# A change to a kernel

A Trainium2 kernel in Tile. Each change is traced through the code before it is run; then its result is given, and at the end why.

## The inputs

From the reference program:

~~~python
D_MODEL = 1024
BATCH = 1
SEQ = 128
DEPTH = 2
DEC_BATCH = 1
DEC_SEQ = 1024
PAST_LEN = 128
GRID_W = 64
ROPE_BASE = 10000.0
EPS = 1e-6
BLK = 128
WINDOW = 128
NEG_INF = -1e30
N_AB = (DEPTH + 1) // 2
N_C = DEPTH // 2
A_HEADS = 8
A_KV_HEADS = 2
A_GROUP = A_HEADS // A_KV_HEADS
A_HEAD_DIM = 64
A_WIDTH = A_HEADS * A_HEAD_DIM
A_KV_WIDTH = A_KV_HEADS * A_HEAD_DIM
A_SCALE = A_HEAD_DIM ** -0.5
SSD_HEADS = 16
SSD_HEAD_DIM = 64
SSD_INNER = SSD_HEADS * SSD_HEAD_DIM
SSD_GROUPS = 2
SSD_STATE = 64
CONV_K = 5
CONV_CH = SSD_INNER + 2 * SSD_GROUPS * SSD_STATE
CHUNK = 128
AB_IN = 2 * A_WIDTH + 2 * A_KV_WIDTH + SSD_INNER + CONV_CH + 2 * SSD_HEADS
AB_OUT_IN = A_WIDTH + SSD_INNER
MLA_HEADS = 16
MLA_NOPE = 64
MLA_ROPE = 32
MLA_V = 64
Q_LORA = 256
KV_LORA = 128
MLA_WIDTH = MLA_HEADS * MLA_V
MLA_IN = Q_LORA + KV_LORA + MLA_ROPE + MLA_WIDTH
MLA_SCALE = (MLA_NOPE + MLA_ROPE) ** -0.5
kernel_name = "hybrid_swa_ssd_mla_prefix_dit_step"
~~~

The reference program's inputs, by name, type and shape:

~~~text
x_prompt: float32 [1, 128, 1024]
x_sample: float32 [1, 1024, 1024]
cache_a_k: float32 [1, 1, 128, 2, 64]
cache_a_v: float32 [1, 1, 128, 2, 64]
state_ssd_fwd: float32 [1, 1, 16, 64, 64]
state_ssd_bwd: float32 [1, 1, 16, 64, 64]
cache_mla_ckv: float32 [1, 1, 128, 128]
cache_mla_kpe: float32 [1, 1, 128, 32]
c: float32 [1, 1024]
c_ctx: float32 [1024]
ada_w: float32 [2, 1024, 3072]
ada_b: float32 [2, 3072]
norm_w: float32 [2, 1024]
ab_w_in: float32 [1, 1024, 3616]
ab_sink: float32 [1, 8]
ab_conv_w: float32 [1, 5, 1280]
ab_conv_b: float32 [1, 1280]
ab_dt_bias: float32 [1, 2, 16]
ab_a_log: float32 [1, 2, 16]
ab_d_skip: float32 [1, 16]
ab_gnorm_w: float32 [1, 1024]
ab_w_out: float32 [1, 1536, 1024]
mla_w_in: float32 [1, 1024, 1440]
mla_q_norm_w: float32 [1, 256]
mla_kv_norm_w: float32 [1, 128]
mla_w_uq: float32 [1, 256, 1536]
mla_w_ukv: float32 [1, 128, 2048]
mla_w_out: float32 [1, 1024, 1024]
final_norm_w: float32 [1024]
~~~

## The kernel

This version passes the check below. Parts that the changes do not touch are left out, as marked.

~~~python
import math
from contextlib import ExitStack
from functools import partial
from itertools import chain, cycle
import numpy as np
import concourse.bass as bass
import concourse.tile as tile
from concourse import mybir
from concourse._compat import with_exitstack
F32 = mybir.dt.float32
F32R = mybir.dt.float32r
AF = mybir.ActivationFunctionType
# ... lines 13 to 15 left out
DRAM = bass.MemoryType.DRAM
D = 1024
NL = 1024
NP = 128
T = NL + NP
NT = T // 128
# ... lines 22 to 28 stand in the diff
GRID_W = 64
ROPE_BASE = 10000.0
SCALE_A = 64 ** -0.5
SCALE_M = 96 ** -0.5
def rope_tables(dim):
    row = np.repeat(np.arange(NL // GRID_W), GRID_W).astype(np.float32)
    col = np.tile(np.arange(GRID_W), NL // GRID_W).astype(np.float32)
    nf = dim // 4
    inv = (np.float32(1.0) / (np.float32(ROPE_BASE) ** (np.arange(nf, dtype=np.float32) / np.float32(nf)))).astype(np.float32)
# ... lines 38 to 40 left out
    sign = np.concatenate([-np.ones(nf), np.ones(nf)] * 2).astype(np.float32)
    cos = np.ones((T, dim), np.float32)
    sin = np.zeros((T, dim), np.float32)
# ... lines 44 to 46 left out
def shape_constants():
    i = np.arange(128)
    ident = np.eye(128, dtype=np.float32)
    upper = (i[:, None] <= i[None, :]).astype(np.float32)
    lower = (i[:, None] >= i[None, :]).astype(np.float32)
    after = (i[:, None] > i[None, :]).astype(np.float32)
    before = (i[:, None] < i[None, :]).astype(np.float32)
    tri = np.stack([upper, lower, after, before, np.ones((128, 128), np.float32)], axis=1)
    c0, s0 = rope_tables(64)
# ... lines 56 to 70 left out
class Segment:
    def __init__(self, name, cols):
        self.name, self.cols, self.free = name, cols, [(0, cols)]
        self.tile = self.dtype = None
    def take(self, n, right):
        n = (n + 7) // 8 * 8
        spans = [f for f in self.free if f[1] - f[0] >= n]
        if not spans:
            return None
        f = spans[-1] if right else spans[0]
        at = f[1] - n if right else f[0]
        self.free.remove(f)
        self.free += [x for x in ((f[0], at), (at + n, f[1])) if x[0] < x[1]]
        self.free.sort()
        return self, at, at + n
    def give(self, a, b):
        out = []
        for a, b in sorted(self.free + [(a, b)]):
            if out and out[-1][1] == a:
                out[-1] = (out[-1][0], b)
            else:
# ... lines 92 to 101 stand in the diff
        s = self.segs[name]
        assert s.free == [(0, s.cols)], (name, s.free)
        if s.dtype != dtype:
# ... lines 105 to 111 stand in the diff
                if got:
                    return got
        assert False, (n, dtype, at, {k: v.free for k, v in self.segs.items()})
class Space:
    def __init__(self, mem, right=False):
        self.mem, self.right, self.rings = mem, right, {}
    def tile(self, shape, dtype, tag=None, name=None, bufs=1, at=None):
        n = int(np.prod(shape[1:]))
        key = tag or name
        if key not in self.rings:
            self.rings[key] = [[self.mem.take(n, dtype, at, self.right) for _ in range(bufs)], 0]
        spans, turn = self.rings[key]
        self.rings[key][1] += 1
        s, a, b = spans[turn % len(spans)]
        assert n <= b - a, key
        v = s.tile[0:shape[0], a:a + n]
        if dtype != s.dtype:
            v = v.bitcast(dtype)
        if len(shape) > 2:
            d = "abcde"[:len(shape) - 1]
            v = v.rearrange(f"p ({' '.join(d)}) -> p {' '.join(d)}", **dict(zip(d[1:], shape[2:])))
        return v
    def reserve(self, key, n, bufs, at=None, dtype=F32):
        assert key not in self.rings, key
        self.rings[key] = [[self.mem.take(n, dtype, at, self.right) for _ in range(bufs)], 0]
    def widen(self, *keys):
# ... lines 138 to 144 stand in the diff
            assert turn % len(spans) == turn % (len(spans) - 1) == 0
            s, a, b = spans.pop()
            s.give(a, b)
    def drop(self, *keys):
        for k in keys:
            for s, a, b in self.rings.pop(k)[0]:
                s.give(a, b)
    def close(self):
        self.drop(*list(self.rings))
    def __enter__(self):
        return self
    def __exit__(self, *a):
        self.close()
class Steps:
    def __init__(self):
        self.now, self.due, self.last = 0, {}, {}
    def after(self, n, f, *a):
        self.due.setdefault(self.now + n, []).append(partial(f, *a))
    def behind(self, n, f, *a):
        self.last.setdefault(self.now + n, []).append(partial(f, *a))
    def tick(self):
        self.now += 1
        for due in (self.due, self.last):
            for f in due.pop(self.now, ()):
# ... lines 169 to 172 left out
def bcast_rows(ap, n):
    return ap.unsqueeze(0).broadcast_to([n] + list(ap.shape))
@with_exitstack
def hybrid_trunk(ctx: ExitStack, tc: tile.TileContext, I, O, dbg=None, stage=99):
    nc = tc.nc
    pe, act, dve, pool, dma = nc.tensor, nc.scalar, nc.vector, nc.gpsimd, nc.sync
# ... lines 179 to 185 stand in the diff
        return t
    def scratch(name, shape):
        return dr.tile(shape, F32, tag=name, name=name)
    def psum(tag, name):
        return ps.tile([128, 512], F32, tag=tag, name=name, bufs=2)
    def split(hi, lo, src, scale=None, lo_eng=None):
        lo_eng = lo_eng or dve
        if scale is None:
            act.copy(hi, src)
# ... lines 195 to 198 left out
    def mm3(out, ah, al, bh, bl, first, last):
        pe.matmul(out, ah, bh, start=first, stop=False)
        pe.matmul(out, ah, bl, start=False, stop=False)
        pe.matmul(out, al, bh, start=False, stop=last)
    ident = const("ident", [128, 128], I["k_ident"])
    sels = {n: const(f"sel{n}", [n + 1, 2], I["k_sel"][4 - n:5]) for n in (2, 4)}
    vecs = cp.tile([128, 96], F32, tag="vecs", name="vecs")
    shift = cp.tile([128, 2, KT, 2], F32, tag="shift", name="shift")
    scl = cp.tile([128, 2, KT, 2], F32, tag="scl", name="scl")
    cond32 = cp.tile([128, KT, 2], F32, tag="cond32", name="cond32")
    condT = cp.tile([128, KT, 4], F32R, tag="condT", name="condT")
    dts = cp.tile([128, NT, 32], F32, tag="dts", name="dts")
    normw = vecs[:, 0:16].rearrange("p (l k) -> p l k", l=2)
    gate_d = scratch("gate_d", [2, 2, D])
    qs_d = scratch("qs_d", [NT, 2, 128, 512])
    qm_d = scratch("qm_d", [NT, 2, 65, 512])
    es_d = scratch("es_d", [NT, 8, 128])
    den_d = scratch("den_d", [NT, 8, 128])
    rd_d = scratch("rd_d", [NT, 8, 128])
# ... lines 218 to 224 stand in the diff
    cum_d = scratch("cum_d", [W16, 2, 128])
    H_d = scratch("H_d", [NLT, 128, D])
    x1_d = scratch("x1_d", [T, D])
    h1_d = scratch("h1_d", [KT, 128, T])
    g1_d = scratch("g1_d", [KT, 128, T])
    o1_d = scratch("o1_d", [KT, 128, T])
# ... lines 231 to 237 stand in the diff
        raw = raw.rearrange("p (k n) -> p k n", k=shape[1])
        dma.dma_start(raw, src)
        return raw
    def slab(src, c0, n=256, scale=None, rows=(0, KT), sp=None, bufs=2, lo_eng=None):
        k0, k1 = rows
        sp = sp or wp
        wh = sp.tile([128, k1 - k0, n], F32R, tag="wh", name="wh", bufs=bufs)
        wl = sp.tile([128, k1 - k0, n], F32R, tag="wl", name="wl", bufs=bufs)
        v = src.rearrange("(k p) n -> p k n", p=128)
        kc = 512 // n
        for k in range(0, k1 - k0, kc):
            raw = raw_block([128, kc, n], v[:, k0 + k:k0 + k + kc, c0:c0 + n])
            split(wh[:, k:k + kc], wl[:, k:k + kc], raw, scale, lo_eng)
        return wh, wl
    def condition():
        with Space(mem) as p:
# ... lines 254 to 256 left out
            th = p.tile([16, 128], F32, name="th")
            act.activation(th, cin, AF.Tanh, scale=0.5)
# ... lines 259 to 261 left out
            full = cond32
            dve.tensor_scalar(full, pt[:, 0:16].rearrange("p (j k) -> p k j", j=2), 0.5, None, ALU.mult)
            split(condT[:, :, 0:2], condT[:, :, 2:4], full)
# ... lines 265 to 272 left out
            pt = psum("tr", "pt")
            pe.transpose(pt[:, 0:96], vrow, ident[0:96, 0:96])
            dve.tensor_copy(vecs, pt[:, 0:96])
            dve.tensor_scalar(vecs[:, 16:76], vecs[:, 16:76], 0.5, None, ALU.mult)
    def modulation(sp, l, j, parts):
        c0 = j * 256
        n = 4 if parts else 2
        rows = cp.tile([5, 256], F32, tag="rows", name="rows", bufs=2)[0:n + 1]
        dma.dma_start(rows[n:n + 1], I["ada_b"][l:l + 1, c0:c0 + 256])
# ... lines 282 to 291 stand in the diff
                    raw = raw_block([128, 2, 256], v[:, k:k + 2, c0:c0 + 256], sp)
                pe.matmul(acc[0:2, 0:256], cond32[:, k], raw[:, k % 2], start=(k == 0), stop=(k == KT - 1))
        act.copy(rows[0:n], acc[0:n, 0:256])
        sel = sels[n]
        cg, ks = j // 4, slice((j % 4) * 2, (j % 4) * 2 + 2)
        if cg < 2:
            pt = psum("tr", "pt")
            for k in range(2):
                pe.matmul(pt[:, 2 * k:2 * k + 2], rows[:, k * 128:(k + 1) * 128], sel, start=True, stop=True)
# ... lines 301 to 303 left out
            else:
                dve.scalar_tensor_tensor(scl[:, l, ks], pv, 1.0, normw[:, l, ks].unsqueeze(2).broadcast_to([128, 2, 2]), ALU.add, ALU.mult)
        else:
            pt = psum("tr", "pt")
            pe.matmul(pt[0:2, 0:256], sel, rows, start=True, stop=True)
            gs = cp.tile([2, 256], F32, tag="gs", name="gs", bufs=1)
            act.copy(gs, pt[0:2, 0:256])
            dma.dma_start(gate_d[l, :, c0 - 2 * D:c0 - 2 * D + 256], gs)
    later = [(0, 8 + j) for j in range(4)] + [(1, j) for j in range(12)]
    def some_modulation(sp, n=1):
        for _ in range(n):
            if later:
                modulation(sp, *later.pop(0), True)
    def rstd_of(p, ssq, n, width):
        r = p.tile([128, width], F32, tag="rstd", name="rstd", bufs=4)
        pool.tensor_scalar(r, ssq, 1.0 / n, EPS, ALU.mult, ALU.add)
        half = p.tile([128, width], F32, tag="rhalf", name="rhalf", bufs=4)
# ... lines 321 to 328 left out
    def weave(main, n_main, aux, n_aux):
        done = 0
        for i, _ in enumerate(main):
            while done < n_aux and done * n_main < n_aux * (i + 1):
                next(aux, None)
                done += 1
        for _ in aux:
            pass
# ... lines 337 to 339 left out
    def transposed(sp, name):
        return [[sp.tile([128, KT, CH], F32R, name=f"{name}{i}{c}") for i in range(2)] for c in range(NCH)]
    condition()
    hp = Space(mem, right=True)
    hT = transposed(hp, "h")
    with Space(mem) as p:
        xh = p.tile([128, NT, D], F32, name="xh", at="G")
        for t in range(NT):
# ... lines 348 to 351 left out
            ssq = p.tile([128, 1], F32, tag="ssq", name="ssq", bufs=4)
# ... lines 353 to 370 left out
    w0 = I["ab_w_in"][0]
    NB = NT + 1
    CACHE = NT
# ... lines 374 to 381 left out
        acc = psum("mm", "acc")
# ... lines 383 to 386 left out
    with Space(mem) as p:
# ... lines 388 to 395 left out
        def rope_tok(p, out, src, t, heads, bufs=2):
# ... lines 397 to 425 left out
        with Space(mem) as wk:
# ... lines 427 to 431 left out
            wh = wk.tile([128, KT, 288], F32R, name="wkvh")
            wl = wk.tile([128, KT, 288], F32R, name="wkvl")
# ... lines 434 to 457 left out
        def query_tile(qp, kv, t, w):
# ... lines 459 to 477 left out
            else:
# ... lines 479 to 481 left out
                for j in range(4):
# ... lines 483 to 485 left out
                    junk = qp.tile([128, 512], F32, tag="junk", name="junk", bufs=2)
# ... lines 487 to 500 left out
            act.copy(erow, pt[0:4, 128:256])
            dma.dma_start(qm_d[t, kv, 64].rearrange("(h n) -> h n", h=4), mrow.bitcast(F32))
            dma.dma_start(es_d[t, kv * 4:kv * 4 + 4], erow)
        def zproj(zp, w):
            for q in range(4):
                for t in range(NT):
                    acc = tok_proj(t, w, 256)
                    th = zp.tile([128, 256], F32, tag="zth", name="zth", bufs=3)
                    act.activation(th, acc, AF.Tanh)
                    dve.scalar_tensor_tensor(th, th, 1.0, acc, ALU.add, ALU.mult)
                    dma.dma_start(z_d[t * 128:(t + 1) * 128, q * 256:(q + 1) * 256], th)
                    if t == 6 and q < 3:
                        wn = zw(q + 1)
                    yield
                w = wn
        with Space(mem) as qp:
            wp.widen("wh", "wl")
            weave(queries(qp, wq), 18, zproj(qp, wz), 36)
        wp.narrow("wh", "wl")
    if stage <= 2:
# ... lines 521 to 531 stand in the diff
        tri = p.tile([128, 5, 128], F32, name="tri")
        dma.dma_start(tri, I["k_tri"])
        alog = p.tile([128, 32], F32, name="alog")
        dma.dma_start(alog, bcast_rows(I["ab_a_log"].rearrange("o a h -> (o a h)"), 128))
        act.activation(alog, alog, AF.Exp)
# ... lines 537 to 544 left out
        dve.tensor_scalar(sv, e, 2.0, None, ALU.add)
# ... lines 546 to 549 left out
        for n in (13, 11, 9, 7, 5, 3):
            dve.scalar_tensor_tensor(po, po, 1.0 / n, s2, ALU.add, ALU.mult)
# ... lines 552 to 588 left out
    def fm_proj(w, b, hT, c):
        acc = psum("mm", "acc")
        ws = slice(b * 128, (b + 1) * 128)
        for k in range(KT):
            mm3(acc[:, 0:CH], w[0][:, k, ws], w[1][:, k, ws], hT[c][0][:, k], hT[c][1][:, k], k == 0, k == KT - 1)
        return acc[:, 0:CH]
    def silu_of(sp, acc):
        th = sp.tile([128, CH], F32, tag="gth", name="gth", bufs=2)
# ... lines 597 to 599 left out
    def attention0(p):
# ... lines 601 to 604 left out
        for t in range(NT):
            tok = slice(t * 128, (t + 1) * 128)
            for kv in range(2):
# ... lines 608 to 611 left out
                if t == NLT:
                    blocks = [(t, None)]
                else:
                    blocks = [(t, None), (CACHE, None)]
# ... lines 616 to 620 left out
                for n, (kb, msk) in enumerate(blocks):
# ... lines 622 to 627 left out
                    ph = p.tile([128, 512], F32R, tag="ph", name="ph", bufs=2)
                    pl = p.tile([128, 512], F32R, tag="pl", name="pl", bufs=1)
                    act.activation(pf, sc, AF.Exp, scale=SCALE_A)
                    act.activation(ph, sc, AF.Exp, scale=SCALE_A)
                    (pool if n % 2 else dve).tensor_tensor(pl, pf, ph.bitcast(F32), ALU.subtract)
                    vh = VH[:, kb, kv]
                    pe.matmul(acc[0:65], vh, ph, start=(n == 0), stop=False)
                    pe.matmul(acc[0:64], VL[:, kb, kv], ph, start=False, stop=False)
                    pe.matmul(acc[0:65], vh, pl, start=False, stop=(n == len(blocks) - 1))
                o = p.tile([65, 512], F32, tag="o", name="o", bufs=2)
                act.copy(o, acc[0:65])
                dma.dma_start(den_d[t, kv * 4:kv * 4 + 4].rearrange("(o h) n -> o (h n)", o=1), o[64:65])
                ov = o[0:64].rearrange("p (pr par n) -> p par pr n", pr=2, par=2)
                for par in range(2):
                    dma.dma_start(o_d[kv * 2:kv * 2 + 2, par * 64:(par + 1) * 64, tok].rearrange("k p n -> p k n"), ov[:, par])
                yield
            dn = p.tile([64, 16], F32, tag="dn", name="dn", bufs=2)
            en = p.tile([64, 16], F32, tag="en", name="en", bufs=2)
            flat = lambda a: a[t].rearrange("s n -> (s n)").rearrange("(p c) -> p c", c=16)
            dma.dma_start(dn, flat(den_d))
            dma.dma_start(en, flat(es_d))
            dve.tensor_tensor(dn, dn, en, ALU.add)
# ... lines 650 to 655 stand in the diff
        pool.memset(ub[:, 0:2], 0.0)
        pool.memset(ub[:, NL + 2:NL + 4], 0.0)
        pool.memset(ub[:, T + 4:T + 6], 0.0)
        def evac(c, acc):
            if c < 2:
                act.copy(ub[:, 2 + c * CH:2 + (c + 1) * CH], acc)
            else:
# ... lines 663 to 668 stand in the diff
            if n < 4:
                ws.append(slab(w0, 2304 + order[n + 1] * 256))
# ... lines 671 to 676 stand in the diff
                tap = lambda j: vecs[:, 16 + j * 10 + fb:17 + j * 10 + fb]
                act.activation(u, ub[:, 0:W], AF.Identity, scale=tap(0), bias=vecs[:, 66 + fb:67 + fb])
                for j in range(1, 5):
                    dve.scalar_tensor_tensor(u, ub[:, j:j + W], tap(j), u, ALU.mult, ALU.add)
                act.activation(th, u, AF.Tanh)
                dve.scalar_tensor_tensor(th, th, 1.0, u, ALU.add, ALU.mult)
                at = lambda t: (t * 128 if t < NLT else NL + 2)
                if fb >= 8:
# ... lines 685 to 691 stand in the diff
                            pe.transpose(pt[:, i * 128:(i + 1) * 128], th[:, at(t0 + i):at(t0 + i) + 128], ident)
# ... lines 693 to 708 stand in the diff
            if next(cv, StopIteration) is StopIteration and all(done):
                break
        p.close()
        for tag in ("ot", "rb", "gth"):
            p4.reserve(tag, CH, 1 if tag == "rb" else 2, "F")
    kvp.close()
    if stage <= 3:
# ... lines 716 to 721 stand in the diff
    wo_todo = [(k, q) for q in range(2) for k in range(12)]
    def out_weights(n):
        for k, q in wo_todo[:n]:
            wh = op5.tile([128, 512], F32R, name=f"woh{k}{q}")
            wl = op5.tile([128, 512], F32R, name=f"wol{k}{q}")
            raw = raw_block([128, 1, 512], wo[k * 128:(k + 1) * 128, q * 512:(q + 1) * 512].unsqueeze(1))
            split(wh, wl, raw[:, 0], vecs[:, 72 + k:73 + k] if k >= 4 else None)
            wos[k, q] = wh, wl
        del wo_todo[:n]
    def gates0(p):
        ws = [slab(w0, 768 + j * 256, scale=0.5) for j in range(2)]
        for c in range(NCH):
            cols = slice(c * CH, (c + 1) * CH)
            for b in range(4):
                ot = p.tile([128, CH], F32, tag="ot", name="ot", bufs=2)
                rb = p.tile([128, 3, 128], F32, tag="rb", name="rb", bufs=1)
                dma.dma_start(ot, o_d[b, :, cols])
                for par in range(2):
                    dma.dma_start(rb[par * 64:(par + 1) * 64], bcast_rows(rd_d[c * 3:c * 3 + 3, b * 2 + par], 64))
                pool.tensor_tensor(ot, ot, rb.rearrange("p t n -> p (t n)"), ALU.mult)
                th = silu_of(p, fm_proj(ws[b // 2], b % 2, hT, c))
                dve.tensor_tensor(th, th, ot, ALU.mult)
                dma.dma_start(a_d[b, :, cols], th)
                yield
            hp.drop(f"h0{c}", f"h1{c}")
# ... lines 747 to 776 stand in the diff
            if c < NLT:
                for d in range(2):
                    off = psum("pre", "off")
                    ds = slice(d * 64, (d + 1) * 64)
                    pe.matmul(off, BC[ds, 1, g], H[ds, cs], start=True, stop=True)
                    t = p.tile([128, 512], F32, tag="rt", name="off", bufs=2)
                    dve.tensor_tensor(heads(t), heads(off), ex[:, d, c * 16 + g * 8:c * 16 + g * 8 + 8].unsqueeze(2).broadcast_to([128, 8, 64]), ALU.mult)
                    pool.tensor_tensor(y[:, cs], y[:, cs], t, ALU.add)
# ... lines 785 to 791 stand in the diff
                    pool.affine_select(cu[:, :, d], cu[:, :, d], [[0, 4], [s, 128]], ALU.is_ge, NEG, base=0, channel_multiplier=-s)
                    for j in range(4):
                        act.activation(cu[:, j, d], cu[:, j, d], AF.Exp, bias=nb[:, d, h0 + j:h0 + j + 1])
                m = cu[:, :, 0]
                dve.tensor_tensor(m, m, cu[:, :, 1], ALU.add)
                dve.tensor_tensor(m, m, G[:, g].unsqueeze(1).broadcast_to([128, 4, 128]), ALU.mult)
                for j in range(4):
                    hc = (u * 4 + j) * 64
                    pe.matmul(acc[:, hc:hc + 64], m[:, j], xs[:, g * 512 + hc:g * 512 + hc + 64], start=(u == 0 and j == 0), stop=(u == 1 and j == 3))
# ... lines 801 to 808 stand in the diff
        for q in range(2):
            pt = psum("tr", "pt")
            for j in range(4):
# ... lines 812 to 902 stand in the diff
    def norm_T(p, l, cond, xh, tok):
        for q in range(2):
# ... lines 905 to 911 stand in the diff
            dma.dma_start(h1_d[q * 4:q * 4 + 4, :, tok].rearrange("k p n -> p k n"), full)
    def residual(p, half, acc, x, gate):
        cs = slice(half * 512, (half + 1) * 512)
        tmp = p.tile([128, 512], F32, tag="rt", name="rt", bufs=2)
        dve.tensor_tensor(tmp, acc, gate[:, cs], ALU.mult)
        pool.tensor_tensor(x[:, cs], x[:, cs], tmp, ALU.add)
    def load_gate(p, l, cond):
        g = p.tile([128, D], F32, tag="gate", name="gate", bufs=1)
        dma.dma_start(g, bcast_rows(gate_d[l, cond], 128))
        return g
    def project_out(p, sp, t, sT, gate):
        tok = slice(t * 128, (t + 1) * 128)
        at = sp.tile([128, 2, 4, 128], F32R, tag="at", name="at", bufs=2)
        raw = p.tile([128, 4, 128], F32, tag="ar", name="ar", bufs=2)
        dma.dma_start(raw, a_d[:, :, tok].rearrange("k p n -> p k n"))
        split(at[:, 0], at[:, 1], raw)
        x = p.tile([128, D], F32, tag="x", name="x", bufs=2)
        dma.dma_start(x, I["x_sample"][0, tok] if t < NLT else I["x_prompt"][0])
        for q in range(2):
            acc = psum("mm", "acc")
            for k in range(12):
                h, l = (at[:, 0, k], at[:, 1, k]) if k < 4 else (sT[:, 0, k - 4], sT[:, 1, k - 4])
                mm3(acc, h, l, *wos[k, q], k == 0, k == 11)
            residual(p, q, acc, x, gate)
        dma.dma_start(x1_d[tok], x)
        ssq = p.tile([128, 1], F32, tag="ssq", name="ssq", bufs=4)
        xn = p.tile([128, D], F32, tag="xn", name="xn", bufs=1)
        act.activation(xn, x, AF.Square, accum_out=ssq)
# ... lines 940 to 949 stand in the diff
            if c is not None:
                sT = sTs[c] if c in sTs else scan_out(p, op5, c)
            if prev is not None:
                project_out(p, op5, prev[0], prev[1], gate)
                if prev[0] == NLT:
                    gate = load_gate(p, 0, 0)
            prev = (c, sT)
    lp.close()
    if stage <= 5:
        dbg("X", x1_d, h1_d)
        return
    mem.set("G", F32R)
    w1 = I["mla_w_in"][0]
    op5.drop(*[f"wo{h}{k}0" for h in "hl" for k in range(12)])
    wms = [Space(mem) for _ in range(4)]
    wm = [slab(w1, 0, 416, rows=(2 * i, 2 * i + 2), sp=wms[i], bufs=1) for i in range(4)]
    op5.close()
    cqp = Space(mem)
    cqh = cqp.tile([128, 2, T], F32R, name="cqh", at="R")
    cql = cqp.tile([128, 2, T], F32R, name="cql", at="R")
# ... lines 970 to 975 left out
    with Space(mem) as p:
        order = [NLT] + list(range(NLT))
# ... lines 978 to 999 left out
        for t in order:
            tok = slice(t * 128, (t + 1) * 128)
# ... lines 1002 to 1006 left out
            for k in range(KT):
                wh, wl = wm[k // 2]
                mm3(acc[:, 0:416], hh[:, k], hl[:, k], wh[:, k % 2], wl[:, k % 2], k == 0, k == KT - 1)
            sq = p.tile([128, 256], F32, tag="sq", name="sq", bufs=2)
            ssq = p.tile([128, 2], F32, tag="ssq", name="ssq", bufs=3)
# ... lines 1012 to 1033 left out
        for sp in wms:
# ... lines 1035 to 1049 left out
    NKT = NK // 128
    KCH = ((0, 512), (512, 512), (1024, 256))
    NSET = 4
    p7, p7a = Space(mem), Space(mem, right=True)
    AK, BK, AQ, BQ = [], [], [], []
    for i in range(NSET):
        AK.append(p7.tile([97, NK], F32R, name=f"AK{i}"))
        BK.append(p7.tile([96, NK], F32R, name=f"BK{i}"))
        AQ.append(p7.tile([97, T], F32R, name=f"AQ{i}"))
        BQ.append(p7.tile([96, T], F32R, name=f"BQ{i}"))
# ... lines 1060 to 1068 left out
    after = steps.after
# ... lines 1070 to 1075 left out
    def until(n):
        t = steps.now + n
        while steps.now < t:
            yield "wait"
    def quad_weights(Q):
        hs = slice(Q * 4, Q * 4 + 4)
# ... lines 1082 to 1087 left out
            raw = p7a.tile([128, 512], F32, tag=("th", "tl")[k], name="wqr")[:, 0:384].rearrange("p (h d) -> p h d", h=4)
# ... lines 1089 to 1103 left out
        after(3, split, kh.rearrange(v, h=4), kl.rearrange(v, h=4), kr.rearrange("p h (a d) -> p h a d", a=2))
# ... lines 1105 to 1111 left out
        acc = spare("acc")
# ... lines 1113 to 1115 left out
    def quad_rope(Q):
        qh, ql, _, _ = quads[Q][0]
# ... lines 1118 to 1132 left out
    def quad_values(Q):
        kh, kl = quads[Q][0][2:]
        tiles = quads[Q][2]
        for pr in range(2):
            tiles.append(p7.tile([128, NKT, 2, 128], F32R, tag="vv", name="vv", bufs=3, at="G"))
# ... lines 1138 to 1145 left out
    def place(Q, pr, acc, dh, dl, cols):
        for a in range(2):
            s, rows = (4 * Q + 2 * pr + a) % NSET, slice(a * 64, (a + 1) * 64)
# ... lines 1149 to 1152 left out
        acc = spare("acc")
# ... lines 1154 to 1160 left out
    def operands(pair):
# ... lines 1162 to 1166 left out
        qh, ql, _, _ = quads[Q][0]
# ... lines 1168 to 1171 left out
    def head_max(h):
# ... lines 1173 to 1188 left out
        for t0, n in ((0, 4), (4, 4), (NLT, 1)):
            pm = p7.tile([128, 4, 3], F32, tag="pm", name="pm", bufs=3)
            spans = [(NL + 128, 128)] if t0 == NLT else [(c * CH, CH) for c in range(3)]
# ... lines 1192 to 1201 left out
    def head_main(h, op, chunks=CHUNKS):
        s, a = h % NSET, h % 2
        for q0, n, kts in chunks:
# ... lines 1205 to 1207 left out
            first = None
            for i, kt in enumerate(kts):
# ... lines 1210 to 1218 left out
                ph = p7.tile([128, 512], F32R, tag="ph", name="ph", bufs=3)[:, 0:n]
# ... lines 1220 to 1240 left out
                first = pf
# ... lines 1242 to 1278 left out
    def final_weights():
        for q in range(2):
            for k in range(KT):
                wh = p8.tile([128, 512], F32R, name=f"w8h{q}{k}")
                wl = p8.tile([128, 512], F32R, name=f"w8l{q}{k}")
# ... lines 1284 to 1294 left out
    def spread(n_main, *aux):
        done = [0] * len(aux)
        for i in range(n_main):
            for k, (g, n) in enumerate(aux):
                while done[k] * n_main < n * (i + 1) and taken.count(steps.now) < 3 and next(g, None) != "wait":
                    done[k] += 1
            yield
        for g, _ in aux:
# ... lines 1303 to 1306 left out
        for _ in stream:
            steps.tick()
    p8 = Space(mem, right=True)
    for pair in range(8):
# ... lines 1311 to 1313 left out
        if pair < 7:
            late.append((head_max(2 * pair + 2), NMAX))
            Q = pair // 2 + 1
# ... lines 1317 to 1341 left out
    with Space(mem) as p:
        for t in range(NT):
            tok = slice(t * 128, (t + 1) * 128)
# ... lines 1345 to 1358 left out
            ssq = p.tile([128, 1], F32, tag="ssq", name="ssq", bufs=4)
# ... lines 1360 to 1372 left out
def kernel(**inputs):
# ... lines 1374 to 1376 left out
    arrays, I, O = {}, {}, {}
    named = {name: np.ascontiguousarray(inputs[name]) for name in _INS}
    named.update(shape_constants())
    for name, a in named.items():
        a = np.ascontiguousarray(a)
        arrays[f"in_{name}_dram"] = a
        I[name] = nc.dram_tensor(f"in_{name}_dram", a.shape, mybir.dt.from_np(a.dtype), kind="ExternalInput").ap()
    for i, (name, shape) in enumerate(_OUTS):
        O[name] = nc.dram_tensor(f"out_{i}_dram", shape, F32, kind="ExternalOutput").ap()
# ... lines 1386 to 1389 left out
~~~

## The check

Each version is built for the chip and then run in the instruction-level simulator with its race detector on. The run must end, and the outputs must be finite and agree with the reference within bounds. A version can fail by a data race, a semaphore race, a deadlock, NaN or inf, wrong values, a read of memory that it has not written, or a refusal by the build. The simulator fills memory that was never written with NaN and refuses most reads of bytes that still belong to an earlier tile. Tile gives a tile its slot at its first write; tiles of one tag take their slots in the order in which the code first writes them, while other ready work may be reordered; a deadlock over slots is found when the kernel is built.

## Change 1, to the kernel above

~~~diff
--- before.py
+++ after.py
@@ -22,7 +22,7 @@
 NLT = NL // 128
 KT = D // 128
 CH = 384
-R_COLS, G_COLS, F_COLS = 31232, 11168, 9400
+R_COLS, S_COLS, G_COLS, F_COLS = 29184, 2304, 11168, 9144
 NCH = T // CH
 EPS = 1e-6
 NEG = -1e30
@@ -92,10 +92,11 @@
                 out.append((a, b))
         self.free = out
 class Memory:
-    def __init__(self, pool, R, G, F):
+    def __init__(self, pool, R, S, G, F):
         self.pool = pool
-        self.segs = {n: Segment(n, c) for n, c in (("R", R), ("G", G), ("F", F))}
+        self.segs = {n: Segment(n, c) for n, c in (("R", R), ("S", S), ("G", G), ("F", F))}
         self.set("R", F32R)
+        self.set("S", F32R)
         self.set("G", F32)
         self.set("F", F32)
     def set(self, name, dtype):
@@ -105,7 +106,7 @@
             s.dtype = dtype
             s.tile = self.pool.tile([128, s.cols], dtype, tag=f"arena{name}", name=f"arena{name}")
     def take(self, n, dtype, at, right):
-        for name in at or ("RGF" if dtype == F32R else "FGR"):
+        for name in at or ("RSGF" if dtype == F32R else "FSGR"):
             s = self.segs[name]
             if at or s.dtype == dtype:
                 got = s.take(n, right)
@@ -138,7 +139,7 @@
         for k in keys:
             spans = self.rings[k][0]
             s, a, b = spans[0]
-            spans.append(self.mem.take(b - a, None, s.name, self.right))
+            spans.append(self.mem.take(b - a, s.dtype, None, self.right))
     def narrow(self, *keys):
         for k in keys:
             spans, turn = self.rings[k]
@@ -179,7 +180,7 @@
     cp = ctx.enter_context(tc.tile_pool(name="const", bufs=1))
     ps = ctx.enter_context(tc.tile_pool(name="ps", bufs=2, space=PSUM))
     dr = ctx.enter_context(tc.tile_pool(name="scratch", bufs=1, space=DRAM))
-    mem = Memory(cp, R_COLS, G_COLS, F_COLS)
+    mem = Memory(cp, R_COLS, S_COLS, G_COLS, F_COLS)
     def const(name, shape, src, dtype=F32):
         t = cp.tile(shape, dtype, tag=name, name=name)
         dma.dma_start(t, src)
@@ -218,7 +219,6 @@
     o_d = scratch("o_d", [4, 128, T])
     a_d = scratch("a_d", [4, 128, T])
     xs_d = scratch("xs_d", [T, D])
-    bt_d = scratch("bt_d", [T, 128])
     bc_d = scratch("bc_d", [2, 128, T])
     z_d = scratch("z_d", [T, D])
     W16 = NT * 16
@@ -231,7 +231,7 @@
     rd1_d = scratch("rd1_d", [16, T])
     NK = NL + 2 * 128
     kp_d = scratch("kp_d", [2, 32, NK])
-    WRB, NG = 4, 7
+    WRB = 4
     wp = Space(mem)
     def raw_block(shape, src, sp=None):
         raw = (sp or wp).tile([128, 512], F32, tag="wr", name="wr", bufs=WRB if sp else 3, at="F")[:, 0:int(np.prod(shape[1:]))]
@@ -282,10 +282,11 @@
         acc = psum("tr", "acc")
         v = I["ada_w"][l].rearrange("(k p) n -> p k n", p=128)
         if parts:
-            wh, wl = slab(I["ada_w"][l], c0, sp=sp, bufs=1)
             for k in range(KT):
-                pe.matmul(acc[0:4, 0:256], condT[:, k], wh[:, k], start=(k == 0), stop=False)
-                pe.matmul(acc[0:4, 0:256], condT[:, k], wl[:, k], start=False, stop=(k == KT - 1))
+                if k % 2 == 0:
+                    wh, wl = slab(I["ada_w"][l], c0, rows=(k, k + 2), sp=sp, bufs=2)
+                pe.matmul(acc[0:4, 0:256], condT[:, k], wh[:, k % 2], start=(k == 0), stop=False)
+                pe.matmul(acc[0:4, 0:256], condT[:, k], wl[:, k % 2], start=False, stop=(k == KT - 1))
         else:
             for k in range(KT):
                 if k % 2 == 0:
@@ -521,11 +522,11 @@
         dbg("KV", KH.bitcast(F32), KL.bitcast(F32), VH.bitcast(F32), VL.bitcast(F32), qm_d, es_d, dts)
         return
     lp = Space(mem, right=True)
-    wdt = lp.tile([128, 2, W16], F32, name="wdt", at="F")
-    decL = lp.tile([128, NLT, 16], F32, name="decL", at="F")
     nb = lp.tile([128, 2, W16], F32, name="nb", at="F")
     ex = lp.tile([128, 2, W16], F32, name="ex", at="F")
     dskip = lp.tile([128, 16], F32, name="dskip", at="F")
+    wdt = lp.tile([128, 2, W16], F32, name="wdt", at="F")
+    decL = lp.tile([128, NLT, 16], F32, name="decL", at="F")
     dma.dma_start(dskip, bcast_rows(I["ab_d_skip"][0], 128))
     def coefficients(p):
         N = NT * 32
@@ -650,6 +651,73 @@
             dve.reciprocal(dn, dn)
             dma.dma_start(flat(rd_d), dn)
             yield
+    def chunk_states(p, fb, xt, Bt):
+        g, h0 = slice(fb // 4 * 64, fb // 4 * 64 + 64), 2 * fb
+        hs = p.tile([128, 2, 64], F32, tag="hs", name="hs", bufs=2)
+        for d in range(2):
+            dma.dma_start(hs[:, d], I[("state_ssd_fwd", "state_ssd_bwd")[d]][0, 0, h0:h0 + 2].rearrange("h p n -> (h p) n"))
+        H = p.tile([128, NLT, 128], F32, tag="H", name="H")
+        by_head = lambda v: v.rearrange("p c (h e) -> p c h e", h=2)
+        yield
+        pt = psum("tr", "pt")
+        pe.transpose(pt[:, 0:128], hs.rearrange("p d n -> p (d n)"), ident)
+        act.copy(H[:, 0], pt[:, 0:128])
+        items = [(half, d, c0) for half in range(2) for d in range(2) for c0 in (4 * half, 4 * half + 2)] + [None]
+        xws, sts = {}, {}
+        first = lambda half, d: 1 if half == d else 5
+        def weigh(it):
+            xw = xws[it] = p.tile([128, 2, 128], F32, tag="xw", name="xw", bufs=3)
+            if it:
+                half, d, c0 = it
+                x = by_head(xt[:, c0:c0 + 2])
+                w = wdt[:, d, c0 * 16:(c0 + 2) * 16].rearrange("p (c h) -> p c h", h=16)[:, :, h0:h0 + 2]
+            else:
+                x = by_head(xt[:, NLT].unsqueeze(1).broadcast_to([128, 2, 128]))
+                w = wdt[:, :, NLT * 16 + h0:NLT * 16 + h0 + 2]
+            pool.tensor_tensor(by_head(xw), x, w.unsqueeze(3).broadcast_to([128, 2, 2, 64]), ALU.mult)
+        def product(it):
+            xw = xws.pop(it)
+            if it:
+                half, d, c0 = it
+                if c0 == 4 * half:
+                    sts[half, d] = psum("tr", "st")
+                st = sts[half, d]
+                for c in (c0, c0 + 1):
+                    i = (c if d == 0 else NLT - 1 - c) + 1
+                    if i < NLT:
+                        pe.matmul(st[0:64, (i - first(half, d)) * 128:(i - first(half, d) + 1) * 128], Bt[:, c, g], xw[:, c - c0], start=True, stop=True)
+            else:
+                st = sts[None] = psum("tr", "st")
+                for d in range(2):
+                    pe.matmul(st[:, d * 64:(d + 1) * 64], xw[:, d], Bt[:, NLT, g], start=True, stop=True)
+        def take(it):
+            if it is None:
+                so = p.tile([128, 2, 64], F32, tag="hs", name="so", bufs=2)
+                act.copy(so, sts[None][:, 0:128].rearrange("p (d n) -> p d n", d=2))
+                for d in range(2):
+                    dma.dma_start(O[("new_state_ssd_fwd", "new_state_ssd_bwd")[d]][0, 0, h0:h0 + 2].rearrange("h p n -> (h p) n"), so[:, d])
+            elif it[2] == 4 * it[0] + 2:
+                half, d, _ = it
+                i0 = first(half, d)
+                n = min(4, NLT - i0)
+                act.copy(H[d * 64:(d + 1) * 64, i0:i0 + n], sts[half, d][0:64, 0:n * 128].rearrange("p (i c) -> p i c", i=n))
+        lag = 5
+        for n in range(len(items) + lag + 1):
+            if n < len(items):
+                weigh(items[n])
+            if 0 <= n - lag < len(items):
+                product(items[n - lag])
+            if 0 <= n - lag - 1 < len(items):
+                take(items[n - lag - 1])
+            yield
+        for i in range(NLT - 1):
+            for h in range(2):
+                e = slice(h * 64, (h + 1) * 64)
+                dve.scalar_tensor_tensor(H[:, i + 1, e], H[:, i, e], decL[:, i, h0 + h:h0 + h + 1], H[:, i + 1, e], ALU.mult, ALU.add)
+        for d in range(2):
+            r = slice(d * 64, (d + 1) * 64)
+            dma.dma_start(H_d[:, r, fb * 128:(fb + 1) * 128].rearrange("i n c -> n i c"), H[r])
+        yield
     def convs(p):
         W = T + 2
         ub = p.tile([128, T + 6], F32, name="ub")
@@ -663,6 +731,8 @@
                 act.copy(ub[:, 2 + 2 * CH:2 + NL], acc[:, 0:NL - 2 * CH])
                 act.copy(ub[:, NL + 4:T + 4], acc[:, NL - 2 * CH:CH])
         order = (4, 0, 1, 2, 3)
+        Bt = p.tile([128, NT, 128], F32, name="Bt")
+        beside = iter(())
         ws = [slab(w0, 2304 + order[0] * 256)]
         for n, sb in enumerate(order):
             w = ws.pop()
@@ -671,6 +741,8 @@
             for b in range(2):
                 for c in range(NCH):
                     evac(c, fm_proj(w, b, hT, c))
+                    for _ in range(4 + c):
+                        next(beside, None)
                 fb = sb * 2 + b
                 u = p.tile([128, W], F32, tag="cv", name="cu", bufs=2)
                 th = p.tile([128, W], F32, tag="cv", name="cth", bufs=2)
@@ -685,7 +757,7 @@
                     dma.dma_start(bc_d[fb - 8][:, 0:NL], th[:, 0:NL])
                     dma.dma_start(bc_d[fb - 8][:, NL:T], th[:, NL + 2:W])
                 if fb < 9:
-                    xt = p.tile([128, NT, 128], F32, tag="cv", name="xt", bufs=2)
+                    xt = p.tile([128, NT, 128], F32, tag="cv", name="xt", bufs=2) if fb < 8 else Bt
                     for t0, n in ((0, 4), (4, 4), (8, 1)):
                         pt = psum("tr", "pt")
                         for i in range(n):
@@ -693,16 +765,17 @@
                         act.copy(xt[:, t0:t0 + n], pt[:, 0:n * 128].rearrange("p (t c) -> p t c", t=n))
                     if fb < 8:
                         dma.dma_start(xs_d.rearrange("(t p) c -> p t c", p=128)[:, :, fb * 128:(fb + 1) * 128], xt)
-                    else:
-                        dma.dma_start(bt_d.rearrange("(t p) c -> p t c", p=128), xt)
+                        beside = chunk_states(p, fb, xt, Bt)
                 some_modulation(p, 2 if n and b else 1)
                 yield
+        yield from beside
     p4, p = Space(mem), Space(mem)
+    mem.set("S", F32)
     with Space(mem, right=True) as pa:
         cv = convs(p)
         at = attention0(pa)
-        p.reserve("wh", 2048, 1, "R")
-        p.reserve("wl", 2048, 1, "R")
+        p.reserve("wh", 512, 2, "R")
+        p.reserve("wl", 512, 2, "R")
         next(cv)
         while True:
             done = [next(at, StopIteration) is StopIteration for _ in range(3)]
@@ -716,6 +789,8 @@
         dbg("A", o_d, xs_d, bt_d, bc_d, z_d, cum_d)
         return
     mem.set("G", F32)
+    mem.set("S", F32R)
+    lp.drop("wdt", "decL")
     wo = I["ab_w_out"][0]
     op5 = Space(mem)
     wos = {}
@@ -747,30 +822,28 @@
             if c == NCH - 1:
                 wp.drop("wh", "wl")
             out_weights(6)
-    def load_xs(p, c, bufs, tag="xs"):
-        x = p.tile([128, D], F32, tag=tag, name="xs", bufs=bufs)
-        dma.dma_start(x, xs_d[c * 128:(c + 1) * 128])
-        return x
     heads = lambda v: v.rearrange("p (h d) -> p h d", d=64)
     sTs = {}
-    def scan_out(p, sp, c, bufs=2, xs=None):
+    def scan_out(p, sp, c):
         tok = slice(c * 128, (c + 1) * 128)
-        BC = p.tile([128, 2, 2, 128], F32, tag="BC", name="BC", bufs=bufs)
+        BC = p.tile([128, 2, 2, 128], F32, tag="BC", name="BC", bufs=2)
         for d in range(2):
             dma.dma_start(BC[d * 64:(d + 1) * 64, 1], bc_d[1, :, tok].rearrange("(g n) t -> n g t", g=2))
         dma.dma_start(BC[0:64, 0], bc_d[0, :, tok].rearrange("(g n) t -> n g t", g=2))
         Gp = psum("pre", "Gp")
         for g in range(2):
             pe.matmul(Gp[:, g * 128:(g + 1) * 128], BC[0:64, 0, g], BC[0:64, 1, g], start=True, stop=True)
-        G = p.tile([128, 2, 128], F32, tag="G", name="G", bufs=bufs)
+        G = p.tile([128, 2, 128], F32, tag="G", name="G", bufs=2)
         act.copy(G, Gp[:, 0:256].rearrange("p (g n) -> p g n", g=2))
-        xs = load_xs(p, c, 2) if xs is None else xs
-        zs = p.tile([128, D], F32, tag="zs", name="zs", bufs=bufs)
+        xs = p.tile([128, D], F32, tag="xs", name="xs", bufs=2)
+        dma.dma_start(xs, xs_d[tok])
+        zs = p.tile([128, D], F32, tag="zs", name="zs", bufs=2)
         dma.dma_start(zs, z_d[tok])
         if c < NLT:
-            H = p.tile([128, D], F32, tag="Hc", name="Hc", bufs=bufs)
-            dma.dma_start(H, H_d[c])
-        y = p.tile([128, D], F32, tag="y", name="y", bufs=bufs)
+            H = p.tile([128, D], F32, tag="Hc", name="Hc", bufs=2)
+            dma.dma_start(H[0:64], H_d[c, 0:64])
+            dma.dma_start(H[64:128], H_d[NLT - 1 - c, 64:128])
+        y = p.tile([128, D], F32, tag="y", name="y", bufs=2)
         pool.tensor_tensor(heads(y), heads(xs), dskip.unsqueeze(2).broadcast_to([128, 16, 64]), ALU.mult)
         for g in range(2):
             cs = slice(g * 512, (g + 1) * 512)
@@ -785,7 +858,7 @@
             acc = psum("o" if c < NLT else "pre", "yacc")
             for u in range(2):
                 h0 = c * 16 + g * 8 + u * 4
-                cu = p.tile([128, 4, 2, 128], F32, tag="cu", name="cu", bufs=bufs)
+                cu = p.tile([128, 4, 2, 128], F32, tag="cu", name="cu", bufs=2)
                 dma.dma_start(cu, bcast_rows(cum_d[h0:h0 + 4], 128))
                 for d in range(2):
                     s = 1 - 2 * d
@@ -801,8 +874,7 @@
             dve.tensor_tensor(y[:, cs], acc, y[:, cs], ALU.add)
             dve.tensor_tensor(y[:, cs], y[:, cs], zs[:, cs], ALU.mult)
         ssq = p.tile([128, 1], F32, tag="ssq", name="ssq", bufs=4)
-        junk = zs if c < NLT else p.tile([128, D], F32, tag="cu", name="junk")
-        act.activation(junk, y, AF.Square, accum_out=ssq)
+        act.activation(zs, y, AF.Square, accum_out=ssq)
         r = rstd_of(p, ssq, D, 1)
         dve.tensor_scalar(y, y, r, None, ALU.mult)
         sT = sp.tile([128, 2, KT, 128], F32R, tag="sT", name="sT", bufs=2)
@@ -812,91 +884,17 @@
                 pe.transpose(pt[:, j * 128:(j + 1) * 128], y[:, (q * 4 + j) * 128:(q * 4 + j + 1) * 128], ident)
             split(sT[:, 0, q * 4:q * 4 + 4], sT[:, 1, q * 4:q * 4 + 4], pt.rearrange("p (k n) -> p k n", k=4))
         return sT
-    def states(p):
-        def weighted(x, d, c, g):
-            xw = p.tile([128, 512], F32, tag=f"xw{d}", name=f"xw{d}", bufs=2)
-            w = wdt[:, d, c * 16 + g * 8:c * 16 + g * 8 + 8].unsqueeze(2).broadcast_to([128, 8, 64])
-            (dve, pool)[d].tensor_tensor(heads(xw), heads(x[:, g * 512:(g + 1) * 512]), w, ALU.mult)
-            return xw
-        made = []
-        def padded(c):
-            b = p.tile([128, 2, 192], F32, tag="bp", name="bp", bufs=2)
-            if len(made) < 2:
-                pool.memset(b, 0.0)
-            made.append(c)
-            dma.dma_start(b[:, :, 64:128], bt_d[c * 128:(c + 1) * 128].rearrange("p (g n) -> p g n", g=2))
-            return b
-        with Space(mem) as ph:
-            hs = ph.tile([128, 8, 2, 64], F32, name="hs")
-            for d in range(2):
-                dma.dma_start(hs[:, :, d], I[("state_ssd_fwd", "state_ssd_bwd")[d]][0, 0].rearrange("(j h) p n -> (h p) j n", h=2))
-            H = p.tile([128, D], F32, tag="H", name="H0", bufs=3)
-            for q in range(2):
-                pt = psum("tr", "pt")
-                for j in range(4):
-                    pe.transpose(pt[:, j * 128:(j + 1) * 128], hs[:, q * 4 + j].rearrange("p d n -> p (d n)"), ident)
-                dve.tensor_copy(H[:, q * 512:(q + 1) * 512], pt)
-        own = {}
-        def part(i):
-            if i not in own:
-                own[i] = p.tile([128, D], F32, tag="H" if i < NLT // 2 else f"own{i}", name="own", bufs=3 if i < NLT // 2 else 1)
-            return own[i]
-        def contribution(c):
-            x = load_xs(p, c, 2)
-            Bc = padded(c)
-            for g in range(2):
-                st = psum("o", "st")
-                cs = slice(g * 512, (g + 1) * 512)
-                for d in range(2):
-                    pe.matmul(st, Bc[:, g, (1 - d) * 64:(3 - d) * 64], weighted(x, d, c, g), start=(d == 0), stop=(d == 1))
-                if c < NLT - 1:
-                    act.copy(part(c)[0:64, cs], st[0:64])
-                if c > 0:
-                    act.copy(part(NLT - 1 - c)[64:128, cs], st[64:128])
-        def context():
-            for key, n in (("xc", D), ("zs", D), ("BC", 512)):
-                p.reserve(key, n, 1, "R")
-            x = load_xs(p, NLT, 1, "xc")
-            Bc = padded(NLT)
-            for d in range(2):
-                st = psum("o", "st")
-                for g in range(2):
-                    xw = weighted(x, d, NLT, g)
-                    for j in range(4):
-                        at = g * 256 + j * 64
-                        pe.matmul(st[:, at:at + 64], xw[:, j * 128:(j + 1) * 128], Bc[:, g, 64:128], start=True, stop=True)
-                so = p.tile([128, 8, 64], F32, tag="so", name="so", bufs=1)
-                act.copy(so, st.rearrange("p (j n) -> p j n", n=64))
-                dma.dma_start(O[("new_state_ssd_fwd", "new_state_ssd_bwd")[d]][0, 0].rearrange("(j h) p n -> (h p) j n", h=2), so)
-            yield
-            sTs[NLT] = scan_out(p, op5, NLT, 1, x)
-            p.drop("so", "xc", "zs", "y", "cu", "BC", "G")
-            yield
-        def step(i, H):
-            dma.dma_start(H_d[i, 0:64], H[0:64])
-            dma.dma_start(H_d[NLT - 1 - i, 64:128], H[64:128])
-            if i < NLT - 1:
-                t = p.tile([128, D], F32, tag="Ht", name="Ht", bufs=1)
-                dve.tensor_tensor(t.rearrange("p (h d) -> p h d", h=16), H.rearrange("p (h d) -> p h d", h=16),
-                                  decL[:, i].unsqueeze(2).broadcast_to([128, 16, 64]), ALU.mult)
-                dve.tensor_tensor(own[i], own[i], t, ALU.add)
-                return own[i]
-        op5.reserve("sT", 2 * D, 1, "R", F32R)
-        for key, n, bufs in (("xs", D, 2), ("xw0", 512, 2), ("xw1", 512, 2), ("Ht", D, 1), ("own6", D, 1)):
-            p.reserve(key, n, bufs)
-        yield from context()
-        for i in range(NLT // 2):
-            for c in (i, NLT - 1 - i):
-                contribution(c)
-                yield
-            H = step(i, H)
-        for i in range(NLT // 2, NLT):
-            H = step(i, H)
+    p5 = Space(mem)
+    p5.reserve("xn", D, 1, "G")
+    op5.reserve("sT", 2 * D, 2, None, F32R)
+    def first_outputs():
+        for c in (NLT, 0):
+            sTs[c] = scan_out(p5, op5, c)
             yield
     for _ in range(3):
         wp.widen("wr")
     with p4 as p:
-        weave(gates0(p), NG, states(p), 15)
+        weave(gates0(p), 12, first_outputs(), 3)
     if stage <= 4:
         dbg("S", a_d, H_d, cum_d, ex, nb)
         return
@@ -905,7 +903,7 @@
             pt = psum("tr", "pt")
             for j in range(4):
                 pe.transpose(pt[:, j * 128:(j + 1) * 128], xh[:, (q * 4 + j) * 128:(q * 4 + j + 1) * 128], ident)
-            full = p.tile([128, 4, 128], F32, tag="nf", name="nf", bufs=2)
+            full = p.tile([128, 4, 128], F32, tag="nf", name="nf", bufs=1)
             bc = lambda v: v[:, l, q * 4:q * 4 + 4, cond].unsqueeze(2).broadcast_to([128, 4, 128])
             dve.tensor_tensor(full, pt.rearrange("p (k n) -> p k n", k=4), bc(scl), ALU.mult)
             dve.tensor_tensor(full, full, bc(shift), ALU.add)
@@ -940,10 +938,9 @@
         r = rstd_of(p, ssq, D, 1)
         dve.tensor_scalar(xn, x, r, None, ALU.mult)
         norm_T(p, 1, 0 if t < NLT else 1, xn, tok)
-    op5.widen("sT")
     out_weights(len(wo_todo))
     wp.drop("wr")
-    with Space(mem) as p:
+    with p5 as p:
         gate = load_gate(p, 0, 1)
         prev = None
         for c in [NLT] + list(range(NLT)) + [None]:
~~~

### Trace

1. Hunks in order.
 - Segment constants: R 31232 to 29184, new S of 2304, F 9400 to 9144.
 - `Memory` gains S. `take` searches RSGF or FSGR. `widen` passes a dtype and no fixed segment.
 - `bt_d` and `NG` go. `modulation` loads slabs two k-rows at a time, `bufs=2`.
 - `wdt` and `decL` move behind `dskip` in `lp`.
 - New generator `chunk_states`: rings `hs` (2), `H`, `xw` (3), PSUM tag `tr`, writes to `H_d` and the two new-state outputs.
 - `convs` keeps `Bt` in SBUF, drives `beside` with `next`, and ends with `yield from beside`.
 - S is set to F32 and back to F32R. `wh`/`wl` reservations become 512 x 2. `wdt` and `decL` are dropped early.
 - `scan_out` reads `H_d[c, 0:64]` and `H_d[NLT - 1 - c, 64:128]`. `states` is replaced by `first_outputs`. `nf` becomes one buffer, `xn` is reserved in G, and `sT` has two spans from the start.

2. Segment total. Old: 31232 + 11168 + 9400 = 51800 columns. New: 29184 + 2304 + 11168 + 9144 = 51800. The total of 207200 bytes per partition is unchanged. The occupancy inside each segment rests partly on omitted lines, so it cannot be formed in full.

3. `modulation`. With rows (k, k+2) and n = 256, `kc = 2`, so one raw block of 512 columns fills `wh` and `wl` of 2 x 256 = 512 columns. This matches `p.reserve("wh", 512, 2, "R")`. `wh[:, k % 2]` picks the right row. Start is set at k = 0 and stop at the second matmul of k = 7. It closes.

4. Index algebra of `chunk_states`. Forward chunk c goes to i = c+1, backward to i = 8-c.
 - (half 0, d 0): i = 1..4, first 1.
 - (0, 1): i = 8, 7, 6, 5, where 8 is skipped, first 5, n = 3.
 - (1, 0): i = 5..8, 8 skipped, first 5.
 - (1, 1): i = 4..1, first 1.

 Every slot of `H` from 1 to 7 is filled for both directions. `H[:, 0]` comes from the transposed `hs`, rows (d n), columns (h p). The changed read `H_d[NLT - 1 - c, 64:128]` matches the unmirrored store. The layout closes.

5. Operands. `st[0:64, ...]` has `Bt[:, c, g]` (128 x 64) as stationary and `xw[:, c - c0]` (128 x 128) as moving operand, at most 4 x 128 = 512 fp32 columns, one bank. Each matmul has its own columns and `start=True`, and nothing accumulates later, so a cleared written-bit harms nothing, as the Trainium skill's PSUM page states: the bits are cleared, not the data. ScalarE reads the PSUM, and GpSimd touches only SBUF. The d = 1 copy starts at partition 0 and ends at 64, both quadrant starts. It closes.

6. The `xw` ring: do three spans hold the live products? `lag = 5`. Step n runs `weigh(items[n])`, and then `product(items[n - lag])`.
 - n = 0: item 0 to span 0.
 - n = 1: item 1 to span 1.
 - n = 2: item 2 to span 2.
 - n = 3: item 3 to span 0, over item 0, which has not been read.
 - n = 5: item 5 to span 2, and then `product(item 0)` reads span 0.

 `Space.tile` returns `spans[turn % len(spans)]`, a view into one arena tile, so no slot wait holds `weigh` back. The dependencies follow code order: item 0's matmul is ordered behind item 3's write and reads item 3's values. Item 3 is (0, 1, c0 = 2), with backward weights and chunks 2 and 3, while item 0 needs forward weights and chunks 0 and 1. The numbers are wrong. It is not a race, because overlapping accesses in one tile are ordered.

7. Does the generator finish? `items` has 2 x 2 x 2 + 1 = 9 entries. The loop runs 9 + 5 + 1 = 15 steps, n = 0..14. One yield stands before it and one after the stores. The first `next` stops after the `hs` loads, and the second runs n = 0. The k-th runs n = k-2, the 16th runs n = 14, and the 17th runs the recurrence and the `H_d` stores.

8. How many calls come? T = 1152 and CH = 384, so NCH = 3. `for _ in range(4 + c)` gives 4 + 5 + 6 = 15 per block. The 15th runs n = 13: `product(None)` and `take` of item 7. Then the block reaches `beside = chunk_states(p, fb, xt, Bt)`, which discards the unfinished generator. `yield from beside` stands after both loops and drains only the last one. The order is (4, 0, 1, 2, 3), so the last is fb = 7.

9. What is lost for fb 0 to 6: n = 14, which is `take(None)` with the two new-state stores, and the tail `dma.dma_start(H_d[:, r, fb * 128:(fb + 1) * 128]...)`. Does any other line write `H_d`? The old `step`, which stored `H_d[i, 0:64]`, is removed, and no other printed line stores it. All of the `convs` loop body around these calls is printed, and nothing in it drains `beside`. Columns 0..895 of `H_d` are therefore never written, and heads 0..13 of both new-state outputs stay unwritten.

10. First reader. `first_outputs` takes c = NLT first, where `if c < NLT` skips `H`. Then c = 0: `dma.dma_start(H[0:64], H_d[c, 0:64])` loads all 1024 columns, 896 of them never written. Such memory holds NaN in the simulator. The next matmul, `pe.matmul(off, BC[ds, 1, g], H[ds, cs], ...)`, reads `H`.

11. Could a deadlock over PSUM slots of `tr` stop the build earlier? `st` is allocated at n = 5, 7, 9, 11 and 13, and the pair in use is taken at n = 7, 9, 11 and 13. No transpose of `convs` comes between `next` calls within a block, since `fm_proj` uses `mm`. The `st` of `None` is left without a later access, so its slot can be released. It closes for fb 0 to 6. For fb 7 the calls come from `yield from beside`, after the steps of attention, part of which is left out.

12. Remaining places. `bt_d` survives in a `dbg` call, but only under `stage <= 3`, and the default is 99. `lp.drop("wdt", "decL")` follows their last readers. For `sT`, NLT takes span 0, chunk 0 takes span 1, and chunk 1 takes span 0 again. In the loop, `project_out` of NLT is issued at c = 0, before the scan of chunk 1, so that closes. `weave` with two yields and 12 main steps ends, because `next(aux, None)` tolerates exhaustion.

13. Weighing. The lag of 5 is too long for three `xw` spans and for 15 calls. The first gives wrong finite values. The second leaves seven eighths of `H_d` unwritten on every schedule, and it also leaves parts of two outputs unwritten. The unwritten state shows before any comparison with the reference, as NaN loaded by `scan_out(p5, op5, 0)`. The cause is a never-written read, so a report worded that way is the nearest alternative. Since such memory is filled with NaN, the forecast is NaN on the way.

Verdict before the run: it produces NaN or inf (chance of passing: 3 in 100).

### Result

The version produced NaN or inf.

~~~text
NonfiniteError: H_d_91 has 57344 nan elements, 87.5%
~~~

## Trying a fix

Steps 6 to 10 found it. The 57344 NaN elements are 64 x 896, 87.5% of the 64 x 1024 read `H_d[c, 0:64]`: columns of fb 0 to 6. A `lag` of 2 must serve both three `xw` spans and 15 calls.

~~~diff
--- before.py
+++ after.py
@@ -702,5 +702,5 @@
                 n = min(4, NLT - i0)
                 act.copy(H[d * 64:(d + 1) * 64, i0:i0 + n], sts[half, d][0:64, 0:n * 128].rearrange("p (i c) -> p i c", i=n))
-        lag = 5
+        lag = 2
         for n in range(len(items) + lag + 1):
             if n < len(items):
~~~

With `lag` 2 the loop has 12 steps. Call 1 loads `hs`, calls 2 to 13 run n = 0..11, and call 14 runs the recurrence and stores, so 15 suffice. Item n + 3 reuses the `xw` span after item n's product. No space total changes, and at most two `st` tiles are open. A value fault hidden behind the NaN in the new state or scan code is the remaining risk, judged small because the layouts closed. Chance of passing: 90 in 100.

The patched version passed the check.

The run confirms that the patched version passes the check; it was not run on a chip. The patch cures the fault: every block reaches its stores, and three `xw` spans hold the live items. It gives up three steps of distance between `weigh` and `product`. 2 is the largest `lag` that serves both the ring and the 15 calls. Draining `beside` before it is replaced would mend the stores, but not the ring.

## Why change 1 failed

The deciding rule comes from the code: a generator replaced before its last step issues none of its remaining instructions. Before the change `step` issued the `H_d` stores inside `states`, and `weave` ended with `for _ in aux: pass`, which ran that generator to its end.

The second fault has its own rule: `Space.tile` hands out spans by turn, as views of one arena tile, so a later write is ordered by code and not held back for a product that the code issues afterwards. The old `weighted` was called inside the matmul that used it in `contribution`, and directly before the matmuls that read it in `context`.

The NaN fill is the simulator's. A chip would be harmed too (not run): it would load whatever `H_d` held before, and heads 0 to 13 of both new-state outputs would never be stored.

The trace in hindsight. Steps 7 to 10 decided it, and they hold when recounted. The first result settles that no build refusal stopped the version first, including the `tr` slot doubt of step 11, which for fb 7 rested on left-out attention lines, and the space doubt of step 2. Step 6 named a second fault, in the three-span `xw` ring. No run shows its effect alone. The patched version does not have it: at `lag = 2` three spans are live and there are three.

To carry over. When a generator is advanced a fixed number of times beside other work and then replaced, count its yields, software lag included, against the calls made, and check that its final stores fall inside them, or drain it before it is replaced. Count the ring's spans against the same lag.
